# A change to a kernel

A Trainium2 kernel in Tile. Each change is traced through the code before it is run; then its result is given, and at the end why.

## The inputs

From the reference program:

~~~python
D_MODEL = 1024
BATCH = 1
SEQ = 1024
DEPTH = 2
DEC_BATCH = 8
DEC_SEQ = 8
PAST_LEN = 8192
PAGE_SIZE = 128
N_MIXERS = 2
N_CONV_LAYERS = (DEPTH + 1) // 2
N_SSM_LAYERS = DEPTH // 2
CONV_WIDTH = 31
GROUP_SIZE = 16
N_GROUPS = D_MODEL // GROUP_SIZE
STATE_DIM = 64
D_FF = int(math.ceil(8 * D_MODEL / 3 / 256)) * 256
EPS = 1e-6
DT_MIN = 1e-3
DT_MAX = 1e-1
kernel_name = "hybrid_conformer_conv_s5_decoder_step"
~~~

The reference program's inputs, by name, type and shape:

~~~text
x_prompt: float32 [1, 1024, 1024]
x_sample: float32 [8, 8, 1024]
cache_conv: float32 [1, 8, 30, 1024]
state_ssm_re: float32 [1, 8, 64, 64]
state_ssm_im: float32 [1, 8, 64, 64]
norm_mix: float32 [2, 1024]
norm_ffn: float32 [2, 1024]
norm_final: float32 [1024]
conv_w_pw1: float32 [1, 1024, 2048]
conv_b_pw1: float32 [1, 2048]
conv_w_dw: float32 [1, 31, 1024]
conv_b_dw: float32 [1, 1024]
conv_ln_g: float32 [1, 1024]
conv_ln_b: float32 [1, 1024]
conv_w_pw2: float32 [1, 1024, 1024]
ssm_lam_re: float32 [1, 64, 64]
ssm_lam_im: float32 [1, 64, 64]
ssm_log_dt: float32 [1, 64]
ssm_b_re: float32 [1, 64, 64, 16]
ssm_b_im: float32 [1, 64, 64, 16]
ssm_c_re: float32 [1, 64, 16, 64]
ssm_c_im: float32 [1, 64, 16, 64]
ssm_d: float32 [1, 1024]
ssm_w_glu: float32 [1, 1024, 2048]
ssm_b_glu: float32 [1, 2048]
ffn_w_gate: float32 [2, 1024, 2816]
ffn_w_up: float32 [2, 1024, 2816]
ffn_w_down: float32 [2, 2816, 1024]
~~~

## The kernel

This version passes the check below. Parts that the changes do not touch are left out, as marked.

~~~python
import math
from contextlib import ExitStack, contextmanager, nullcontext
import concourse.bass as bass
import concourse.tile as tile
from concourse import mybir
from concourse._compat import with_exitstack
F32 = mybir.dt.float32
F32R = mybir.dt.float32r
I32 = mybir.dt.int32
AF = mybir.ActivationFunctionType
ALU = mybir.AluOpType
P = 128
D = 1024
NFB = D // P
SEQ = 1024
NB, NS = 8, 8
L = 8
NCK = SEQ // L
NCOL = NB + NCK
NT = L * NCOL
# ... lines 21 to 27 left out
YLAG = 2
LAG = 2
LATE = 4
G, C, PS = 64, 16, 64
GF = P // C
GU = GF // 2
# ... lines 34 to 37 left out
TB = 68
CH = ((0, 408), (408, 408), (816, 272))
HT, QT = NT // 2, NT // 4
NPR, NKP = NFF // 2, NFB // 2
K_GM0, K_GF0, K_GM1, K_GF1, K_GFIN = 0, 8, 16, 24, 32
# ... lines 43 to 45 left out
K_GREP = K_DREP + G
K_BREP = K_GREP + G
# ... lines 48 to 53 left out
NK = K_RJ + P + L
@with_exitstack
def decoder_kernel(ctx: ExitStack, tc: tile.TileContext, A):
    nc = tc.nc
    V, S, PE, GP, SP = nc.vector, nc.scalar, nc.tensor, nc.gpsimd, nc.sync
    cpool = ctx.enter_context(tc.tile_pool(name="cpool", bufs=1))
# ... lines 60 to 64 left out
    dram = ctx.enter_context(tc.tile_pool(name="dram", bufs=1, space=bass.MemoryType.DRAM))
    cst = cpool.tile([P, NK], F32, name="cst")
    ident = cst[:, K_ID : K_ID + P]
    ones = cpool.tile([P, P], F32, name="ones")
    GP.memset(ones, 1.0)
    def big(name, dt=F32):
        return bpool.tile([P, NT], dt, tag="big", name=name)
    def claim(t):
        GP.memset(t[:, :1], 0.0)
    @contextmanager
    def later(n):
        at = tc.cur_priority
        tc.cur_priority = at + n
        yield
        tc.cur_priority = at
    def col(k, i=0):
        return cst[:, k + i : k + i + 1]
    def mm_bank(name):
        return psum.tile([P, 512], F32, tag="mm", name=name)
    def aux_bank(name):
        return paux.tile([P, 512], F32, tag="aux", name=name)
    def banks(name):
        return [mm_bank(f"{name}_{i}") for i in range(3)]
    def fetch_weight(src, name):
        w = wpool.tile([P, D], F32, tag="w", name=name, bufs=3)
        SP.dma_start(w, src)
        return w, name
    def split_weight(w, name, behind=None, ordered=False):
        wh = wpool.tile([P, D], F32R, tag="wg", name=f"{name}h", bufs=6)
# ... lines 94 to 96 left out
        wl = wpool.tile([P, D], F32R, tag="wg", name=f"{name}l", bufs=6)
        with tc.issue_after(behind.ins) if behind else nullcontext():
            V.tensor_sub(wl, w, wh.bitcast(F32))
        return wh, wl
    def load_weight(src, name, behind=None):
        return split_weight(*fetch_weight(src, name), behind)
    def product(ps, w, wcols, x, first, last, chunks=range(len(CH))):
        wh, wl = w[0][:, wcols], w[1][:, wcols]
        for i, (a, b) in enumerate(((wh, x[0]), (wh, x[1]), (wl, x[0]))):
            for c in chunks:
                o, n = CH[c]
                PE.matmul(ps[c][:, :n], a, b[:, o : o + n], start=first and i == 0, stop=last and i == 2)
    def kcols(k):
        return slice(k * P, (k + 1) * P)
    def split_scaled(x, gain, name):
        h = big(f"{name}h", F32R)
        tc.keep_in_program_order(S.activation(h, x, AF.Copy, scale=gain))
        lo = big(f"{name}l", F32R)
        V.scalar_tensor_tensor(lo, x, gain, h.bitcast(F32), op0=ALU.mult, op1=ALU.subtract)
        return h, lo
    def split(x, name):
        h = big(f"{name}h", F32R)
        S.activation(h, x, AF.Copy)
        lo = big(f"{name}l", F32R)
        V.tensor_sub(lo, x, h.bitcast(F32))
        return h, lo
    class sums:
        mm = out = root = dg = None
    def feature_sum(accs, o, n, scale, add, name):
        nb = n // TB
        ps = aux_bank(f"{name}ps")
        for c in range(nb):
            b = o + c * TB
            for i, acc in enumerate(accs):
                sums.mm = PE.matmul(
                    ps[:TB, c : c + 1], acc[:, b : b + TB], ones[:, 0:1], start=i == 0, stop=i == len(accs) - 1
                )
# ... lines 134 to 150 stand in the diff
                E.tensor_mul(q, q, t)
        return q
    def diagonal(q, o, n, name, place=big, E=V):
        dg = place(f"{name}dg")
        nb = n // TB
        sums.dg = E.tensor_mul(
            dg[:TB, :n].rearrange("p (c t) -> p c t", t=TB),
            ident[:TB, :TB].unsqueeze(1).to_broadcast([TB, nb, TB]),
            q[:, :nb].unsqueeze(2).to_broadcast([TB, nb, TB]),
        )
        return dg
    def spread(q, out, o, n, name, place=big, at=0, E=V):
        dg = diagonal(q, o, n, name, place, E)
        for i, (co, cn) in enumerate(CH):
            if o <= co < o + n:
                ps = aux_bank(f"{name}p{i}")
                PE.matmul(ps[:, :cn], ones[:TB], dg[:TB, co - o : co - o + cn], start=True, stop=True)
                S.activation(out[:, co - at : co - at + cn], ps[:, :cn], AF.Copy)
    def spread_steps(q, ps, o, n, name, E):
        dg = diagonal(q, o, n, name, E=E)
        for j in range(o // NCOL, (o + n) // NCOL):
            PE.matmul(
                ps[:, :NCOL],
                cst[:TB, K_RJ + L - j : K_RJ + L - j + P],
                dg[:TB, j * NCOL - o : (j + 1) * NCOL - o],
                start=o == HT and j == o // NCOL,
                stop=o == QT and j == (o + n) // NCOL - 1,
            )
    class SquareSum:
# ... lines 180 to 182 left out
        def add(self, x, fb, o=0, n=NT):
            c = slice(o, o + n)
            E = GP if self.pool(fb, o) else V
            if self.acc is None:
# ... lines 187 to 191 left out
            else:
                self.k += 1
                t = self.piece(f"{self.name}sq{self.k}")
                S.activation(t[:, :n], x[:, c], AF.Square)
                self.last = E.tensor_add(acc, acc, t[:, :n])
        def inv(self, o, n, E=V):
            nm = f"{self.name}_{o}"
            return inv_sqrt(feature_sum([self.acc], o, n, 1.0 / D, EPS, nm), nm, E)
    xt = []
    SP.dma_start(cst[:, :K_GFIN], A["cst"][:, :K_GFIN])
    first_w = []
    for fb in range(NFB):
        t = big(f"x{fb}")
        SP.dma_start(t, A["xT"][fb * P : (fb + 1) * P])
        xt.append(t)
        if fb < 2:
            first_w.append(fetch_weight(A["pw1"][fb * NFB], f"p{'vg'[fb]}0"))
    SP.dma_start(cst[:, K_GFIN:], A["cst"][:, K_GFIN:])
    silu = spool.tile([P, 1], F32, tag="silu", name="silu", bufs=1)
    GP.memset(silu, 0.0)
    S.activation(silu, silu, AF.Copy)
    xn = []
    for fb in range(NFB):
        xn.append(split_scaled(xt[fb], col(K_GM0, fb), f"c{fb}"))
# ... lines 216 to 218 left out
    for fb in (0, 1, 3, 5, 2, 4, 6, 7):
        t = accs[0] if fb == 2 else accs[1] if fb == 0 else big(f"r0sq{fb}")
        if fb in (0, 1, 3):
# ... lines 222 to 224 left out
        if fb in (1, 3, 5):
# ... lines 226 to 232 left out
    dg = big("rsdg")
# ... lines 234 to 236 left out
    prev = cpool.tile([TB, NT // TB], F32, name="prev")
    V.tensor_copy(prev, q)
    ssm = {}
    def ssm_parameters():
# ... lines 241 to 281 left out
        V.tensor_scalar(q, q, magic, None, op0=ALU.subtract)
# ... lines 283 to 296 left out
        V.tensor_scalar(fh, fh, 768.0, None, op0=ALU.subtract)
# ... lines 298 to 304 left out
        for lv in range(NLV):
            V.tensor_scalar(tr[:, lv * G : (lv + 1) * G], fh, float(L << lv), None, op0=ALU.mult)
        V.tensor_scalar(tq, tr, magic, None, op0=ALU.add)
        V.tensor_scalar(tq, tq, magic, None, op0=ALU.subtract)
        V.tensor_sub(tr, tr, tq)
        for lv in range(NLV):
            t = tr[:, lv * G : (lv + 1) * G]
            V.scalar_tensor_tensor(t, fl, float(L << lv), t, op0=ALU.mult, op1=ALU.add)
        V.tensor_scalar(tq, tr, magic, None, op0=ALU.add)
        V.tensor_scalar(tq, tq, magic, None, op0=ALU.subtract)
# ... lines 315 to 331 left out
        V.tensor_scalar(zsf, zsf, col(K_SIG), None, op0=ALU.mult)
# ... lines 333 to 336 left out
        V.tensor_scalar(nr, ar, 1.0, None, op0=ALU.subtract)
# ... lines 338 to 349 left out
        V.tensor_scalar(t1, cfi, col(K_KI), None, op0=ALU.mult)
        V.scalar_tensor_tensor(kcr, cfr, col(K_KR), t1, op0=ALU.mult, op1=ALU.add)
        V.tensor_scalar(t1, cfr, col(K_KI), None, op0=ALU.mult)
        V.scalar_tensor_tensor(kci, cfi, col(K_KR), t1, op0=ALU.mult, op1=ALU.subtract)
# ... lines 354 to 378 left out
        for nm in ("v1", "w1", "tt", "tc", "ts"):
            ssm[nm] = [dram.tile([P, D], F32, name=f"st_{nm}{fb}") for fb in range(NFB)]
# ... lines 381 to 396 left out
    def ssm_tables(pool, u):
        fb, half = u // 2, u % 2
        g0 = u * GU
        gs = slice(g0, g0 + GU)
# ... lines 401 to 434 left out
        shape = [P, GU, C, L + 1]
# ... lines 436 to 453 left out
        ps = aux_bank(f"kr{u}")
# ... lines 455 to 465 left out
        tv = tt[:, :512].rearrange("p (gc i) -> p gc i", i=L)
        V.tensor_scalar(tv, kv, col(K_MJ, 0), None, op0=ALU.mult)
# ... lines 468 to 472 left out
    def rotations(fb):
        gs = slice(fb * GF, (fb + 1) * GF)
        tcos, tsin, t1 = [big(f"rot{fb}_{i}") for i in range(3)]
        cv, sv, tmp = [t[:, :D].rearrange("p (g n) -> p g n", n=NCK) for t in (tcos, tsin, t1)]
        GP.tensor_copy(cv[:, :, 0], ssm["zc"][:, 0, gs])
        GP.tensor_copy(sv[:, :, 0], ssm["zs"][:, 0, gs])
        for lv in range(NLV):
            k = 1 << lv
            shp = [P, GF, k]
            ck = ssm["zc"][:, lv, gs].unsqueeze(2).to_broadcast(shp)
            sk = ssm["zs"][:, lv, gs].unsqueeze(2).to_broadcast(shp)
            c0, s0 = cv[:, :, :k], sv[:, :, :k]
            c1, s1 = cv[:, :, k : 2 * k], sv[:, :, k : 2 * k]
            ta = tmp[:, :, :k]
            GP.tensor_mul(c1, c0, ck)
            GP.tensor_mul(ta, s0, sk)
            GP.tensor_sub(c1, c1, ta)
            GP.tensor_mul(s1, s0, ck)
            GP.tensor_mul(ta, c0, sk)
            GP.tensor_add(s1, s1, ta)
        SP.dma_start(ssm["tc"][fb], tcos[:, :D])
        SP.dma_start(ssm["ts"][fb], tsin[:, :D])
# ... lines 495 to 512 left out
    def operand(out, n, spec, get, E, temp, EL=V):
# ... lines 514 to 520 left out
    def halfprod(ps, a, ac, an, b, first, last, subs=(0, 1), at=0):
        for i, (ah, bh) in enumerate(((0, 0), (0, 1), (1, 0))):
            for s in subs:
                bo = bh * HT + s * QT
                mm = PE.matmul(
# ... lines 526 to 534 left out
    class Mixed:
# ... lines 536 to 539 left out
        def temp(self, nm=""):
# ... lines 541 to 559 left out
        def combine(self, i, p):
# ... lines 561 to 564 left out
            E = V if p == NKP - 1 or p % 2 and i != 4 else GP
# ... lines 566 to 574 left out
        def after(self, i, last):
# ... lines 576 to 592 left out
    def ffn_up(layer, name, mixed, tp, temp, extra=None):
# ... lines 594 to 603 left out
        def seven(q, *works, first=False):
# ... lines 605 to 619 left out
            for i, share in shares.items():
                if first:
                    mixed.before(i)
                for (kind, c, done), raw in zip(works, raws):
                    nm = f"{name}{kind}{q}"
                    g = wpool.tile([P, D], F32R, tag="wg", name=f"{nm}a{i}", bufs=6)
                    operand(
                        g, 512, ASUM[i], raw.get, GP,
                        lambda: tp.tile([P, 512], F32, tag="ws", name=f"{nm}s{i}", bufs=2),
# ... lines 629 to 631 left out
                    for p in range(NKP):
                        mm = halfprod(ps, g, p * P, 512, comb[i, p], p == 0, p == NKP - 1)
                    for w, sign, begin, last in share:
                        for s in range(2):
# ... lines 636 to 638 left out
                            else:
                                evac = (V.tensor_add if sign > 0 else V.tensor_sub)(t, t, m)
# ... lines 641 to 649 left out
        for q in range(NPR):
            t0, t1 = big(f"{name}t{q}_0"), big(f"{name}t{q}_1")
            c = {"11": t0[:, :HT], "12": t0[:, HT:], "21": t1[:, :HT], "22": t1[:, HT:]}
            def gated(w):
                o = (int(w[1]) - 1) * HT
                r = mixed.ratio[:, o : o + HT]
                E = V if q == 0 and w == "21" else GP
# ... lines 657 to 662 left out
            if q > 0:
                evac = seven(q, gate)
# ... lines 665 to 673 left out
            else:
                evac = seven(q, up)
# ... lines 676 to 681 left out
    def ffn_down(layer, name, on_chunk, on_block, before_last, ws, bg, bs):
# ... lines 683 to 712 left out
        def operands(i, p):
            last = i == order[-1]
# ... lines 715 to 717 left out
                ga = wpool.tile([P, D], F32R, tag="wg", name=f"{name}da{i}_{p}", bufs=6)
# ... lines 719 to 722 left out
            nm = f"{name}d{i}_{p}"
            operand(
                ga, 512, ASUM[i], lambda w: raw("a", w, p, i), GP,
                lambda: ws.tile([P, 512], F32, tag="ws", name=f"{nm}s", bufs=2),
# ... lines 727 to 742 left out
        def done(j, w, o=None, n=HT):
# ... lines 744 to 801 left out
        for p in range(NPR):
            if p >= len(ops):
                ops.append(operands(i, p))
            for j in range(NJ):
                mm = halfprod([bank[j]], ops[p][0], j * P, 512, ops[p][1], p == 0, p == NPR - 1, (0,))
# ... lines 807 to 811 left out
        def end(j, s):
# ... lines 813 to 820 left out
        for j in range(NJ):
            with tc.issue_after(sums.mm.ins) if j == NJ - 1 else nullcontext():
                for p in range(NPR):
                    mm = halfprod([bank[j]], ops[p][0], j * P, 512, ops[p][1], p == 0, p == NPR - 1, (1,), 1)
# ... lines 825 to 842 left out
    yt, ln = [], {}
    with tc.tile_pool(name="conv", bufs=2) as cv:
        def pointwise(fb):
            if fb == 0:
                wv, wg = first_w
            else:
                wv = load_weight(A["pw1"][fb], f"pv{fb}", added if fb == 1 else ln["first"])
                wg = load_weight(A["pw1"][NFB + fb], f"pg{fb}", ln["first"])
            pv, pg = banks(f"pv{fb}"), banks(f"pg{fb}")
            if fb == 0:
                for k in range(NFB):
                    product(pv, wv, kcols(k), xn[k], k == 0, k == NFB - 1)
                    with tc.issue_after(summed.ins) if k == NFB - 2 else nullcontext():
                        product(pg, wg, kcols(k), xn[k], k == 0, k == NFB - 1)
            else:
                for p, w in ((pv, wv), (pg, wg)):
# ... lines 859 to 861 left out
            for p, (o, n) in zip(pv, CH):
                V.tensor_mul(v[:, o : o + n], p[:, :n], rs[:, o : o + n])
            for p, (o, n) in zip(pg, CH):
                m = V.tensor_mul(sg[:, o : o + n], p[:, :n], rs[:, o : o + n])
            ln.setdefault("first", m)
            S.activation(sg, sg, AF.Sigmoid, bias=col(K_B1G, fb))
            V.scalar_tensor_tensor(v, v, col(K_B1V, fb), sg, op0=ALU.add, op1=ALU.mult)
            return v
        def toeplitz(wr, fb, q):
            shp = [P, 2 * NM, C, L]
            t = cv.tile(shp, F32, tag="tz", name=f"tz{fb}_{q}", bufs=3)
            with tc.issue_after(squared.ins) if fb == 0 else nullcontext():
                ln["toeplitz", q] = (V if fb >= NFB - 2 and q % 2 else GP).tensor_mul(
                    t,
                    wr[:, q * 2 * NM : (q + 1) * 2 * NM].unsqueeze(2).to_broadcast(shp),
                    cst[:, K_MC : K_MC + C].unsqueeze(1).unsqueeze(3).to_broadcast(shp),
                )
            return t
        def relayout(fb, v):
            f0 = slice(fb * P, (fb + 1) * P)
            vj = v.rearrange("p (j n) -> p j n", n=NCOL)
            vs = dram.tile([P, L, NCK], F32, name=f"vs{fb}")
            SP.dma_start(vs, vj[:, :, NB:])
            u = big(f"u{fb}")
            uv = u[:, : GF * (PADC + NCK)].rearrange("p (g n) -> p g n", g=GF)
            GP.memset(uv[:, :, :PADC], 0.0)
            SP.dma_start(uv[:, :, PADC:], vs.rearrange("(g c) j n -> (c j) g n", g=GF))
            tail = cv.tile([P, L, 4], F32, tag="tail", name=f"tail{fb}")
            V.tensor_copy(tail, vj[:, :, NCOL - 4 :])
            SP.dma_start(A["vtail"][f0], tail)
            win = cv.tile([P, NB, WIN], F32, tag="win", name=f"win{fb}")
            SP.dma_start(win, A["cache"][f0])
            V.tensor_copy(win[:, :, HIST:].rearrange("p b j -> p j b"), vj[:, :, :NB])
            SP.dma_start(A["vwin"][f0], win)
            y = big(f"y{fb}")
            ysm = y.rearrange("p (j n) -> p j n", n=NCOL)[:, :, :NB].rearrange("p j b -> p b j")
            part = cv.tile([P, 2, NB, NS], F32, tag="part", name=f"part{fb}")
            for k in range(W):
                acc, x, tap = part[:, k % 2], win[:, :, k : k + NS], col(K_TAP, fb * W + k)
                if k < 2:
                    with tc.issue_after(ln["first"].ins) if fb < 2 else nullcontext():
                        V.tensor_scalar(acc, x, tap, None, op0=ALU.mult)
                else:
                    V.scalar_tensor_tensor(acc, x, tap, acc, op0=ALU.mult, op1=ALU.add)
            V.tensor_add(ysm, part[:, 0], part[:, 1])
            wr = cv.tile([P, GF * NM, L], F32, tag="wr", name=f"wr{fb}")
            SP.dma_start(wr, A["wrep"][fb])
            return uv, wr, y
        def depthwise(fb, uv, wr, y):
            yu = big(f"yu{fb}")
            yuv = yu[:, : GF * NCK].rearrange("p (g n) -> p g n", g=GF)
            ys = dram.tile([P, L, NCK], F32, name=f"ys{fb}")
            for h in range(2):
                ps = aux_bank(f"dw{fb}_{h}")
                for g in range(GU):
                    if g % 2 == 0:
                        tz = toeplitz(wr, fb, h * 2 + g // 2)
                    for m in range(NM):
                        PE.matmul(
                            ps[:, g * P : (g + 1) * P],
                            tz[:, (g % 2) * NM + m].rearrange("p c i -> p (c i)"),
                            uv[:, h * GU + g, PADC - m : PADC - m + NCK],
                            start=m == 0,
                            stop=m == NM - 1,
                        )
                if fb < NFB - LATE:
                    evac = S.activation(yu[:, h * 512 : (h + 1) * 512], ps, AF.Copy)
                else:
                    for g in range(GU):
                        b = K_BREP + (fb - (NFB - LATE)) * GF + h * GU + g
                        gc = slice(g * NCK, (g + 1) * NCK)
                        evac = S.activation(
                            yuv[:, h * GU + g], ps[:, gc], AF.Identity, bias=cst[:, b : b + 1]
                        )
                    late_moments(fb, h, yuv[:, h * GU : (h + 1) * GU])
                hp = slice(h * PS, (h + 1) * PS)
                SP.dma_start(
                    ys[hp].rearrange("(g c) i n -> (c i) g n", g=GU), yuv[:, h * GU : (h + 1) * GU]
                )
                SP.dma_start(y.rearrange("p (j n) -> p j n", n=NCOL)[hp, :, NB:], ys[hp])
            return evac
        def prepare_late():
            dg = diagonal(ln["m"], 0, NT, "ls", E=GP)
            ps = aux_bank("ls")
            for j in range(L):
                PE.matmul(
                    ps[:, :NCOL],
                    cst[:TB, K_RJ + L - j : K_RJ + L - j + P],
                    dg[:TB, j * NCOL : (j + 1) * NCOL],
                    start=j == 0,
                    stop=j == L - 1,
                )
            ln["steps"] = big("cs")[:, :NCOL]
            S.activation(ln["steps"], ps[:, :NCOL], AF.Copy)
        def late_samples(fb):
            def sample(t):
                return t.rearrange("p (j n) -> p j n", n=NCOL)[:, :, :NB]
            y = sample(staged[fb][2])
            V.scalar_tensor_tensor(y, y, col(K_BDW, fb), sample(ln["c"]), op0=ALU.add, op1=ALU.subtract)
            sq = cv.tile([P, L, NB], F32, tag="lsq", name=f"lsq{fb}", bufs=1)
            S.activation(sq, y, AF.Square)
            for acc, x in (("s", y), ("q", sq)):
                V.tensor_add(sample(ln[acc]), sample(ln[acc]), x)
        def late_moments(fb, h, y):
            first, last = fb == NFB - LATE and h == 0, fb == NFB - 1 and h == 1
            both = big(f"late{fb}_{h}")
            t, sq = both[:, : GU * NCOL], both[:, GU * NCOL :]
            tv = t.rearrange("p (g n) -> p g n", g=GU)
            GP.memset(tv[:, :, :NB], 0.0)
            V.tensor_sub(tv[:, :, NB:], y, ln["steps"][:, NB:].unsqueeze(1).to_broadcast([P, GU, NCK]))
            S.activation(sq, t, AF.Square)
            if first:
                ln["late"] = both
            elif not last:
                V.tensor_add(ln["late"], ln["late"], both)
            if fb < NFB - 1:
                return
            if not last:
                nb = NT // TB
                ln["whole"] = mm_bank("ln")
                for i, x in enumerate((ln["s"], ln["q"])):
                    for k in range(nb):
                        at = i * nb + k
                        PE.matmul(
                            ln["whole"][:TB, at : at + 1],
                            x[:, k * TB : (k + 1) * TB],
                            ones[:, 0:1],
                            start=True,
                            stop=True,
                        )
                ln["sums"] = [[mm_bank(f"late{s}_{i}") for i in range(2)] for s in range(2)]
                both = ln["late"]
            for s, banks in enumerate(ln["sums"]):
# ... lines 995 to 1001 stand in the diff
                            start=not last and g == 0,
                            stop=last and g == GU - 1,
                        )
        def moments(fb):
            bias = col(K_BDW, fb)
            if fb < NFB - LATE:
                if fb == 0:
                    ln["s"] = big("lnsum")
                    V.tensor_scalar(ln["s"], yt[0], bias, None, op0=ALU.add)
                else:
                    V.scalar_tensor_tensor(ln["s"], yt[fb], bias, ln["s"], op0=ALU.add, op1=ALU.add)
                if fb < NFB - LATE - 1:
                    return
                ln["c"], ln["q"] = big("lnc"), big("lnsq")
                ln["m"] = feature_sum([ln["s"]], 0, NT, 2.0 / D, 0.0, "lc")
                spread(ln["m"], ln["c"], 0, NT, "lc")
                prepare_late()
                V.scalar_tensor_tensor(ln["s"], ln["c"], -float(NFB - LATE), ln["s"], op0=ALU.mult, op1=ALU.add)
                for k in range(fb + 1):
                    deviations(k)
            elif fb < NFB - 2:
                late_deviations(fb)
        def late_deviations(fb, o=0, n=NT):
            y, c = [t[:, o : o + n].rearrange("p (j n) -> p j n", n=NCOL)[:, :, NB:] for t in (yt[fb], ln["c"])]
            V.tensor_sub(y, y, c)
        def deviations(fb):
            V.scalar_tensor_tensor(yt[fb], yt[fb], col(K_BDW, fb), ln["c"], op0=ALU.add, op1=ALU.subtract)
            if fb == 0:
                S.activation(ln["q"], yt[fb], AF.Square)
            else:
                t = big(f"lnd{fb}")
                S.activation(t, yt[fb], AF.Square)
                V.tensor_add(ln["q"], ln["q"], t)
        staged = []
        for fb in range(NFB + LAG):
            if fb == 1:
                with later(400):
                    ssm_parameters()
            if 4 <= fb < 6:
                if fb == 4:
                    transpose_powers()
                replicate_powers((fb - 4) * C // 2, C // 2)
            if fb < NFB:
                staged.append(relayout(fb, pointwise(fb)))
            if 2 <= fb < NFB:
                rotations(fb - 2)
            if fb >= LAG:
                k = fb - LAG
                if k == NFB - LATE:
                    moments(k - 1)
                    for i in range(k, fb):
                        late_samples(i)
                if NFB - LATE <= k and fb < NFB:
                    late_samples(fb)
                evac = depthwise(k, *staged[k])
                yt.append(staged[k][2])
                if k > 0 and k != NFB - LATE:
                    with tc.issue_after(evac.ins):
                        moments(k - 1)
    with tc.tile_pool(name="lnp", bufs=2) as lp:
        def chunk_tile(tag, name, bufs=2):
# ... lines 1063 to 1068 stand in the diff
        tc.keep_in_program_order(S.activation(silu, silu, AF.Silu))
        for t, late in zip((sm, var), ln["sums"]):
# ... lines 1071 to 1097 stand in the diff
                if fb > 1:
                    with tc.issue_after(last[fb % 2].ins):
                        if fb >= NFB - 2:
                            late_deviations(fb, o, n)
                        V.tensor_mul(y, y, lr[:, :n])
                else:
                    V.tensor_mul(y, y, lr[:, :n])
                last[fb % 2] = V.tensor_sub(y, y, lm[:, :n])
                S.activation(y, y, AF.Silu, bias=col(K_LNB, fb), scale=col(K_LNG, fb))
# ... lines 1107 to 1123 stand in the diff
    with ExitStack() as st:
        tab, mix = [st.enter_context(tc.tile_pool(name=nm, bufs=2)) for nm in ("tab", "mix0")]
        ahead = 3
        p2w = [load_weight(A["pw2"][fb], f"pw2_{fb}") for fb in range(ahead)]
        p2p = [[None] * len(CH) for _ in range(ahead)]
        for ci in range(len(CH)):
            for fb in range(ahead):
                p2p[fb][ci] = mm_bank(f"p2_{fb}_{ci}")
            for k in range(NFB):
                for fb in range(ahead):
                    product(p2p[fb], p2w[fb], kcols(k), yn[k], k == 0, k == NFB - 1, (ci,))
# ... lines 1135 to 1146 stand in the diff
        for fb in range(ahead, NFB):
            t = xt[fb]
            w = load_weight(A["pw2"][fb], f"pw2_{fb}")
            ps = banks(f"p2_{fb}")
            for k in range(NFB):
                product(ps, w, kcols(k), yn[k], k == 0, k == NFB - 1)
            for p, (o, n) in zip(ps, CH):
                V.tensor_add(t[:, o : o + n], t[:, o : o + n], p[:, :n])
# ... lines 1155 to 1164 stand in the diff
        fb = turn[at]
        stash[fb] = {}
        for nm in ("v1", "w1", "tt", "tc", "ts"):
            if at >= 3 and nm in ("tc", "ts") or at == 1 and nm in ("tt", "tc", "ts"):
                t = wpool.tile([P, D], F32, tag="wg", name=f"ld_{nm}{fb}", bufs=6)
            elif at == 1:
                t = wpool.tile([P, D], F32, tag="w", name=f"ld_{nm}{fb}", bufs=3)
            else:
                t = big(f"ld_{nm}{fb}")
            SP.dma_start(t[:, :D], ssm[nm][fb])
            stash[fb][nm] = t
    hs = [dram.tile([P, L, NCOL], F32, name=f"hs{fb}") for fb in range(NFB)]
    rsu = cpool.tile([P, NCOL], F32, name="rsu")
    step_ps = []
    def store_x(fb, o, n):
        js = slice(o // NCOL, (o + n) // NCOL)
        SP.dma_start(hs[fb][:, js], xt[fb][:, o : o + n].rearrange("p (j n) -> p j n", n=NCOL))
    def step_scales(ss, o, n):
        E = V if o < HT else GP
        q = ss.inv(o, n, E)
        yield
        if not step_ps:
            step_ps.append(aux_bank("steps"))
        spread_steps(q, step_ps[0], o, n, f"steps{o}", E)
        V.tensor_copy(prev[:, o // TB : (o + n) // TB], q)
    with layer0:
        bg, bs = [layer0.enter_context(tc.tile_pool(name=nm, bufs=2)) for nm in ("bg0", "bs0")]
        ffn_down(0, "f0", step_scales, store_x, lambda: [load_stash(fb) for fb in range(2)], ws, bg, bs)
    su = {}
    def load_u(at):
        fb = turn[at]
        su[fb] = big(f"su{fb}").rearrange("p (g n) -> p g n", g=GF)
        return SP.dma_start(su[fb], hs[fb].rearrange("(g c) j n -> (c j) g n", g=GF))
    with tc.tile_pool(name="ssm", bufs=6) as sm:
        s0 = sm.tile([P, G, NB], F32, tag="s0", name="s0", bufs=1)
        pend = sm.tile([P, G, NB], F32, tag="pend", name="pend", bufs=1)
        fc = sm.tile([P, G], F32, tag="fc", name="fc", bufs=1)
        fs = sm.tile([P, G], F32, tag="fs", name="fs", bufs=1)
        def swapped(at):
            fb = turn[at]
            if at == 0:
                for h in range(2):
                    x = su[fb][:, h * GU : (h + 1) * GU]
                    V.tensor_mul(x, x, step_ps[0][:, :NCOL].unsqueeze(1).to_broadcast([P, GU, NCOL]))
                V.tensor_copy(rsu, step_ps[0][:, :NCOL])
            else:
                GP.tensor_mul(su[fb], su[fb], rsu.unsqueeze(1).to_broadcast([P, GF, NCOL]))
# ... lines 1212 to 1222 left out
        def state_inputs(fb, hf):
            st, uv = stash[fb], su[fb]
            pst = aux_bank(f"pq{fb}_{hf}")
            p1 = [mm_bank(f"p1_{fb}_{hf}_{pr}") for pr in range(2)]
            halves[fb, hf] = p1, pst
            for k in range(GU):
# ... lines 1229 to 1233 left out
                PE.matmul(
                    pst[:, k * NCK : (k + 1) * NCK],
                    st["v1x"][:, gl].rearrange("p h q -> p (h q)"),
                    uv[:, gl, NB:],
# ... lines 1238 to 1240 left out
        def states(fb, hf):
            st = stash[fb]
            p1, pst = halves[fb, hf]
            g0 = fb * GF + hf * GU
            gs = slice(g0, g0 + GU)
# ... lines 1246 to 1248 left out
            rot, rt, cw = [sm.tile([P, 576], F32, tag="r", name=f"r{fb}_{hf}_{i}") for i in range(3)]
# ... lines 1250 to 1252 left out
            cwv = cw[:, : GU * (NCOL + 1)].rearrange("p (g n) -> p g n", g=GU)
            swv = sw[:, : GU * (NCOL + 1)].rearrange("p (g n) -> p g n", g=GU)
            for pr in range(2):
                p1v = p1[pr][:, : 2 * NCOL].rearrange("p (g n) -> p g n", g=2)
                q = slice(pr * 2, pr * 2 + 2)
                V.tensor_mul(rotv[:, q], p1v[:, :, NB:], cosv[:, q])
                S.activation(pend[:, g0 + pr * 2 : g0 + pr * 2 + 2], p1v[:, :, :NB], AF.Copy)
            V.tensor_mul(rt[:, :512], pst, st["ts"][:, o : o + 512])
            V.tensor_add(rot[:, :512], rot[:, :512], rt[:, :512])
            for k in range(GU):
                V.tensor_tensor_scan(
                    rtv[:, k],
                    ssm["m8"][:, g0 + k : g0 + k + 1].to_broadcast([P, NCK]),
# ... lines 1266 to 1270 left out
            S.activation(cwv[:, :, :NB], s0[:, gs], AF.Copy)
            V.memset(cwv[:, :, NB : NB + 1], 0.0)
            V.memset(swv[:, :, : NB + 1], 0.0)
            V.tensor_mul(cwv[:, :, NB + 1 :], rtv, cosv)
            turned = V.tensor_mul(swv[:, :, NB + 1 :], rtv, sinv)
            S.activation(fc[:, gs], cwv[:, :, NCOL], AF.Copy)
            S.activation(fs[:, gs], swv[:, :, NCOL], AF.Copy)
            halves[fb, hf] = cwv, swv
            return turned
        def outputs(fb, hf, yu):
            st, uv = stash[fb], su[fb]
            cwv, swv = halves.pop((fb, hf))
            for pr in range(2):
                py = (mm_bank if pr == 0 else aux_bank)(f"py{fb}_{hf}_{pr}")
                pyv = py[:, : 2 * NCOL].rearrange("p (g n) -> p g n", g=2)
                for i in range(2):
                    k = pr * 2 + i
                    gl = hf * GU + k
                    gc = slice(gl * P, (gl + 1) * P)
                    PE.matmul(pyv[:, i], st["tt"][:, gc], uv[:, gl], start=True, stop=False)
                    PE.matmul(pyv[:, i], st["w1"][:, gc], cwv[:, k, :NCOL], start=False, stop=False)
                    PE.matmul(pyv[:, i], st["w1s"][:, gc], swv[:, k, :NCOL], start=False, stop=True)
                gl = hf * GU + pr * 2
                S.activation(yu[:, gl * NCOL : (gl + 2) * NCOL], py[:, : 2 * NCOL], AF.Gelu_apprx_tanh)
        gs = [dram.tile([P, L, NCOL], F32, name=f"gs{fb}") for fb in range(NFB)]
        def store_y(fb, yu):
# ... lines 1297 to 1304 stand in the diff
            GP.tensor_sub(lo, y, h.bitcast(F32))
            return h, lo
        first = load_u(0)
        swapped(0)
        with tc.issue_after(first.ins):
            load_u(1)
            SP.dma_start(s0, A["s0"])
            wg0 = fetch_weight(A["glu"][NFB], "gg0")
        swapped(1)
        wg0 = split_weight(*wg0)
        pg0 = banks("gg0")
        state_inputs(turn[0], 0)
        yn = {}
        for at, fb in enumerate(turn):
            if at + 2 < NFB:
# ... lines 1320 to 1326 stand in the diff
                if hf == 0:
                    state_inputs(fb, 1)
                elif at + 1 < NFB:
                    state_inputs(turn[at + 1], 0)
                outputs(fb, hf, yu)
            store_y(fb, yu)
            if at + 2 < NFB:
                swapped(at + 2)
            if at > 0:
                yn[turn[at - 1]] = halved(turn[at - 1], y)
# ... lines 1337 to 1343 stand in the diff
        V.tensor_add(fx, fx, fc)
        SP.dma_start(A["stp"], fx)
        s0x = sm.tile([P, G, NB], F32, tag="s0x", name="s0x", bufs=1)
        SP.dma_start(s0x, A["s0x"])
        shp = [P, G, NB]
        with tc.issue_after(turned.ins):
            V.tensor_mul(s0, s0, ssm["p8"].unsqueeze(2).to_broadcast(shp))
            V.tensor_mul(s0x, s0x, ssm["q8"].unsqueeze(2).to_broadcast(shp))
        V.tensor_add(s0, s0, s0x)
        V.tensor_add(s0, s0, pend)
        SP.dma_start(A["sts"], s0)
    layer1 = ExitStack()
    ws = layer1.enter_context(tc.tile_pool(name="ws1", bufs=2))
    with ExitStack() as st:
        up, mix = [st.enter_context(tc.tile_pool(name=nm, bufs=2)) for nm in ("up1", "mix1")]
        xt = []
        for fb in range(NFB):
# ... lines 1361 to 1371 stand in the diff
                    product(p, w, kcols(k), yn[k], k == turn[0], k == turn[-1])
            part(pv, wv, turn[:done])
            part(pg, wg, turn[done:])
            part(pv, wv, turn[done:])
            sg = big(f"gs_{fb}")
            for p, (o, n) in zip(pg, CH):
                S.activation(sg[:, o : o + n], p[:, :n], AF.Sigmoid, bias=col(K_BGG, fb))
            for p, (o, n) in zip(pv, CH):
                V.scalar_tensor_tensor(
                    sg[:, o : o + n], p[:, :n], col(K_BGV, fb), sg[:, o : o + n], op0=ALU.add, op1=ALU.mult
                )
            V.tensor_add(xt[fb], xt[fb], sg)
            if fb == 0:
                scale1 = big("scale1")
                spread(prev, scale1, 0, NT, "scale1")
                mixed = Mixed(1, K_GF1, "f1", scale1, mix, (0, 1, 2, 3))
            mixed.feed(fb)
        ffn_up(1, "f1", mixed, ws, lambda: up.tile([P, HT], F32, tag="u0", name="u0", bufs=6))
    def finish(ss, o, n):
        rs = big(f"fin{o}r")
        claim(rs)
        q = ss.inv(o, n)
        yield
        def place(nm):
            return fin.tile([P, HT], F32, tag="bs", name=nm, bufs=2)
        dg = diagonal(q, o, n, f"fin{o}", place)
        ps = aux_bank(f"fin{o}")
        PE.matmul(ps[:, :n], ones[:TB], dg[:TB, :n], start=True, stop=True)
        S.activation(rs[:, :n], ps[:, :n], AF.Copy)
        share = {HT: 4, HT + QT: NFB, 0: 5}.get(o, 1)
        w = 4 if o >= HT else 2
        yield
        for fb0 in range(0, NFB, w):
            y = big(f"o{fb0}_{o}")[:, : w * n].rearrange("p (f n) -> p f n", f=w)
            for k in range(w):
                fb = fb0 + k
                if fb < share:
                    S.activation(y[:, k], xt[fb][:, o : o + n], AF.Copy, scale=col(K_GFIN, fb))
                    GP.tensor_mul(y[:, k], y[:, k], rs[:, :n])
                else:
                    V.scalar_tensor_tensor(
                        y[:, k], xt[fb][:, o : o + n], col(K_GFIN, fb), rs[:, :n], op0=ALU.mult, op1=ALU.mult
                    )
            out = A["yT"][fb0 * P : (fb0 + w) * P, o : o + n].rearrange("(f p) n -> p f n", p=P)
            SP.dma_start(out, y)
            yield
    with layer1:
        bg, fin = [layer1.enter_context(tc.tile_pool(name=nm, bufs=2)) for nm in ("bg1", "bs1")]
        ffn_down(1, "f1", finish, None, None, ws, bg, fin)
_OUT = {
    "yT": (D, NT),
    "vtail": (D, L, 4),
    "vwin": (D, NB, WIN),
    "stp": (P, G),
    "sts": (P, G, NB),
}
def _layout(i):
# ... lines 1429 to 1431 left out
    xp = i["x_prompt"][0].reshape(NCK, L, D).transpose(2, 1, 0)
    xs = i["x_sample"].transpose(2, 1, 0)
    a["xT"] = np.concatenate([xs, xp], axis=2).reshape(D, NT)
    def blocks(w):
        k, n = w.shape
# ... lines 1437 to 1452 left out
    cst = np.zeros((P, NK), f32)
# ... lines 1454 to 1469 left out
        return np.repeat(v.reshape(G, C).T, L, axis=0)
# ... lines 1471 to 1526 left out
    for k, shape in _OUT.items():
# ... lines 1528 to 1533 left out
~~~

## The check

Each version is built for the chip and then run in the instruction-level simulator with its race detector on. The run must end, and the outputs must be finite and agree with the reference within bounds. A version can fail by a data race, a semaphore race, a deadlock, NaN or inf, wrong values, a read of memory that it has not written, or a refusal by the build. The simulator fills memory that was never written with NaN and refuses most reads of bytes that still belong to an earlier tile. Tile gives a tile its slot at its first write; tiles of one tag take their slots in the order in which the code first writes them, while other ready work may be reordered; a deadlock over slots is found when the kernel is built.

## Change 1, to the kernel above

~~~diff
--- before.py
+++ after.py
@@ -134,17 +134,15 @@
         s = spool.tile([TB, nb], F32, tag="st", name=f"{name}s", bufs=8)
         sums.out = V.tensor_scalar(s, ps[:TB, :nb], scale, add, op0=ALU.mult, op1=ALU.add)
         return s
-    def inv_sqrt(s, name, E=V, between=lambda: None):
+    def inv_sqrt(s, name, E=V):
         sh = list(s.shape)
         q, t = [spool.tile(sh, F32, tag="st", name=f"{name}{i}", bufs=8) for i in "qt"]
         V.tensor_scalar(q.bitcast(I32), s.bitcast(I32), -0.5, float(0x5F3759DF), op0=ALU.mult, op1=ALU.add)
         for _ in range(3):
             E.tensor_mul(t, q, s)
-            between()
             if E is V:
                 V.scalar_tensor_tensor(t, t, -0.5, q, op0=ALU.mult, op1=ALU.mult)
                 sums.root = V.scalar_tensor_tensor(q, t, 1.5, q, op0=ALU.add, op1=ALU.mult)
-                between()
             else:
                 E.tensor_mul(t, t, q)
                 E.tensor_scalar(t, t, -0.5, 1.5, op0=ALU.mult, op1=ALU.add)
@@ -995,7 +993,7 @@
                 for i in range(2):
                     for g in range(GU):
                         o = (s * GU + g) * NCOL + i * TB
-                        PE.matmul(
+                        ln["mm"] = PE.matmul(
                             banks[i][:TB, :L],
                             both[:, o : o + TB],
                             cst[:, K_MJ : K_MJ + L],
@@ -1063,6 +1061,9 @@
             return lp.tile([P, CH[0][1]], F32, tag=tag, name=name, bufs=bufs)
         nb = NT // TB
         ps = ln["whole"]
+        scale0 = big("scale0")
+        with tc.issue_after(ln["toeplitz", 2].ins), tc.issue_after(ln["mm"].ins):
+            spread(prev, scale0, 0, NT, "scale0", E=GP)
         sm, var = [lp.tile([TB, nb], F32, tag="ls", name=f"ls{i}", bufs=2) for i in range(2)]
         V.tensor_scalar(sm, ps[:TB, :nb], 1.0 / D, None, op0=ALU.mult)
         V.tensor_scalar(var, ps[:TB, nb : 2 * nb], 1.0 / D, EPS, op0=ALU.mult, op1=ALU.add)
@@ -1071,27 +1072,25 @@
             tv = t.rearrange("p (j i) -> p i j", i=2)
             for i in range(2):
                 V.scalar_tensor_tensor(tv[:, i], late[i][:TB, :L], 1.0 / D, tv[:, i], op0=ALU.mult, op1=ALU.add)
-        def scales(o, n, var, sm, between):
-            sq = lp.tile(list(sm.shape), F32, tag="lm", name=f"lm{o}", bufs=2)
-            V.tensor_mul(sq, sm, sm)
-            V.tensor_sub(var, var, sq)
-            between()
-            q = inv_sqrt(var, f"lv{o}", between=between)
-            V.tensor_mul(sm, sm, q)
+        sq = lp.tile([TB, nb], F32, tag="lm", name="lm", bufs=1)
+        V.tensor_mul(sq, sm, sm)
+        V.tensor_sub(var, var, sq)
+        root = inv_sqrt(var, "lv")
+        V.tensor_mul(sm, sm, root)
+        def scales(o, n):
             out = []
-            for nm, t in (("r", q), ("m", sm)):
+            for nm, t in (("r", root), ("m", sm)):
                 out.append(chunk_tile(f"ln{nm}", f"ln{nm}{o}", 2))
-                spread(t, out[-1], o, n, f"l{nm}{o}", lambda x: chunk_tile("dg", x), o)
+                b = t[:, o // TB : (o + n) // TB]
+                spread(b, out[-1], o, n, f"l{nm}{o}", lambda x: chunk_tile("dg", x), o)
             return out
-        with tc.issue_after(ln["toeplitz", 2].ins):
-            for fb in range(NFB - 2, NFB):
-                rotations(fb)
         yn = [(big(f"n{fb}h", F32R), big(f"n{fb}l", F32R)) for fb in range(NFB)]
         def apply(o, n, lr, lm):
             c = slice(o, o + n)
             def low(fb):
                 h, lo = yn[fb]
-                V.tensor_sub(lo[:, c], yt[fb][:, c], h[:, c].bitcast(F32))
+                E = GP if fb % 2 else V
+                lows[E] = E.tensor_sub(lo[:, c], yt[fb][:, c], h[:, c].bitcast(F32))
             last = [None, None]
             for fb in range(NFB):
                 y = yt[fb][:, c]
@@ -1107,17 +1106,18 @@
                 S.activation(yn[fb][0][:, c], y, AF.Copy)
                 if fb > 0:
                     low(fb - 1)
-                yield
             low(NFB - 1)
-        work = iter(())
-        for o, n in CH:
-            b = slice(o // TB, (o + n) // TB)
-            pair = scales(o, n, var[:, b], sm[:, b], lambda: next(work, None))
-            for _ in work:
-                pass
-            work = apply(o, n, *pair)
-        for _ in work:
-            pass
+        lows = {}
+        pairs = []
+        for i, (o, n) in enumerate(CH):
+            if i < 2:
+                pairs.append(scales(*CH[i]))
+            apply(o, n, *pairs[i])
+            if i == 0:
+                pairs.append(scales(*CH[2]))
+        with tc.issue_after(lows[GP].ins):
+            for fb in range(NFB - 2, NFB):
+                rotations(fb)
     xt = []
     layer0 = ExitStack()
     ws = layer0.enter_context(tc.tile_pool(name="ws0", bufs=2))
@@ -1135,12 +1135,10 @@
             if ci == 0:
                 for fb in range(NFB):
                     xt.append(big(f"xr{fb}"))
-                    SP.dma_start(xt[fb], A["xT"][fb * P : (fb + 1) * P])
+                    loaded = SP.dma_start(xt[fb], A["xT"][fb * P : (fb + 1) * P])
             for fb in range(ahead):
                 o, n = CH[ci]
                 V.tensor_add(xt[fb][:, o : o + n], xt[fb][:, o : o + n], p2p[fb][ci][:, :n])
-        scale0 = big("scale0")
-        spread(prev, scale0, 0, NT, "scale0")
         mixed = Mixed(0, K_GF0, "f0", scale0, mix, (0, 1, 2))
         for fb in range(ahead):
             mixed.feed(fb)
@@ -1155,10 +1153,11 @@
             mixed.feed(fb)
         def tables(f, after):
             if TU <= f < NU + TU:
-                with tc.issue_after(after.ins):
+                with tc.issue_after(after.ins), tc.issue_after(loaded.ins):
                     for _ in ssm_tables(tab, f - TU):
                         pass
-        ffn_up(0, "f0", mixed, ws, lambda: tab.tile([P, 576], F32, tag="b", name="u0", bufs=5)[:, :HT], tables)
+        with tc.issue_after(loaded.ins):
+            ffn_up(0, "f0", mixed, ws, lambda: tab.tile([P, 576], F32, tag="b", name="u0", bufs=5)[:, :HT], tables)
     stash = {}
     turn = [*range(1, NFB, 2), *range(0, NFB, 2)]
     def load_stash(at):
@@ -1297,8 +1296,7 @@
             S.dma_start(gs[fb].rearrange("(g c) i n -> (c i) g n", g=GF), yu.rearrange("p (g n) -> p g n", g=GF))
         def load_y(fb):
             y = big(f"sy{fb}")
-            SP.dma_start(y.rearrange("p (j n) -> p j n", j=L), gs[fb])
-            return y
+            return y, SP.dma_start(y.rearrange("p (j n) -> p j n", j=L), gs[fb])
         def halved(fb, y):
             h, lo = big(f"g{fb}h", F32R), big(f"g{fb}l", F32R)
             S.activation(h, y, AF.Copy)
@@ -1320,7 +1318,7 @@
                 load_u(at + 2)
                 load_stash(at + 2)
             if at > 0:
-                y = load_y(turn[at - 1])
+                y, _ = load_y(turn[at - 1])
             yu = big(f"syu{fb}")
             for hf in range(2):
                 turned = states(fb, hf)
@@ -1337,7 +1335,8 @@
             if at >= YLAG:
                 k = turn[at - YLAG]
                 product(pg0, wg0, kcols(k), yn[k], at == YLAG, False)
-        yn[turn[-1]] = halved(turn[-1], load_y(turn[-1]))
+        y, loaded = load_y(turn[-1])
+        yn[turn[-1]] = halved(turn[-1], y)
         fx = sm.tile([P, G], F32, tag="fx", name="fx", bufs=1)
         for i in range(2):
             V.tensor_copy(fx[i * PS : (i + 1) * PS], fs[(1 - i) * PS : (2 - i) * PS])
@@ -1361,11 +1360,12 @@
             t = big(f"xg{fb}")
             SP.dma_start(t, hs[fb].rearrange("p j n -> p (j n)"))
             xt.append(t)
-            wv = load_weight(A["glu"][fb], f"gv{fb}")
-            if fb == 0:
-                wg, pg, done = wg0, pg0, NFB - YLAG
-            else:
-                wg, pg, done = load_weight(A["glu"][NFB + fb], f"gg{fb}"), banks(f"gg{fb}"), 0
+            with tc.issue_after(loaded.ins) if fb == 1 else nullcontext():
+                wv = load_weight(A["glu"][fb], f"gv{fb}")
+                if fb == 0:
+                    wg, pg, done = wg0, pg0, NFB - YLAG
+                else:
+                    wg, pg, done = load_weight(A["glu"][NFB + fb], f"gg{fb}"), banks(f"gg{fb}"), 0
             pv = banks(f"gv{fb}")
             def part(p, w, ks):
                 for k in ks:
~~~

### Trace

1. The hunks, in order.
- `inv_sqrt` loses the `between` callback; pool tag "st" unchanged.
- The late matmul handle is kept as `ln["mm"]`; the instruction is unchanged.
- `scale0 = big("scale0")` and its `spread` move to the head of the "lnp" block, with `E=GP`; tags "big" and "aux".
- `scales` is split: `sq`, `root`, `sm` are computed once over [68, 16]; `scales(o, n)` slices them; tags "lm", "st", "lnr", "lnm", "dg". The last two `rotations` leave; `low` alternates V and GP.
- `apply` stops being a generator; a new loop orders `scales` and `apply`; `rotations(6)`, `rotations(7)` follow, behind `lows[GP]`.
- The `xr` load is named `loaded`; the old `scale0` spread goes.
- `ssm_tables` and `ffn_up` are issued after `loaded`.
- `load_y` returns a pair; both callers unpack it; `loaded` is rebound.
- GLU weight loads of `fb == 1` are issued after the new `loaded`.

2. Removing `between`. The callback only advanced `work`. The other printed caller, `SquareSum.inv`, passes `(…, nm, E)`, which fits the new signature. A caller in the left-out lines 226 to 236 is not printed.

3. The moved `spread(prev, scale0, 0, NT, "scale0", E=GP)`. Is `prev` written? `V.tensor_copy(prev, q)` stands before the conv block, and its rewrite in `step_scales` comes later, so the values equal those of the old position. Only `diagonal` runs on E: `dg[:68, :1088]`, `ident` and `prev` are all SBUF, legal for GP. The PSUM evacuation stays `S.activation(out[...], ps[:, :cn], AF.Copy)`. The edge to `ln["toeplitz", 2]`: q = 2 is even, so that handle is a GP instruction traced earlier, and `ln["mm"]` is an earlier matmul. Both edges point backwards in trace order, so neither closes a cycle alone. `ln["whole"]` and `ln["sums"]` are "mm" banks; the spread takes "aux" banks, released by its own copies. `scale0` now holds one "big" slot through the layer norm; the pool's depth is in left-out lines, so that total cannot be formed.

4. Whole-width statistics. NT = 8·136 = 1088, nb = 16. `sm`, `var`, `sq`, `q`, `t` are [68, 16] fp32, 64 bytes per partition. Slices: chunk 0 is columns 0:6, chunk 1 is 408//68 = 6 to 12, chunk 2 is 12 to 1088//68 = 16. `diagonal` reads `q[:, :nb]` with nb = 6, 6, 4, matching. All ops are elementwise per column, so the values are those of the per-chunk form. `spread(..., o, n, ..., at=o)` writes `out[:, 0:cn]` for the one chunk with `o <= co < o + n`.

5. The new loop, by hand.
- i = 0: `i < 2`, `pairs = [scales(CH[0])]`. `apply(0, 408, *pairs[0])`. Then `i == 0`: `pairs = [S0, S2]`, where S2 is `scales(*CH[2])`.
- i = 1: `i < 2`, `pairs.append(scales(*CH[1]))` gives `[S0, S2, S1]`. `apply(408, 408, *pairs[1])` receives S2.
- i = 2: `apply(816, 272, *pairs[2])` receives S1.

So the list index and the chunk disagree for i = 1 and i = 2.

6. What does chunk 1 read? S2's tiles come from `chunk_tile`, shape `[P, CH[0][1]]` = [128, 408]. For o = 816, n = 272 the spread's only write is `S.activation(out[:, co - at : co - at + cn], ...)` with co − at = 0, cn = 272: columns 0:272. `apply` with n = 408 runs `V.tensor_mul(y, y, lr[:, :n])`, reading `lnr816[:, :408]`, and `V.tensor_sub(y, y, lm[:, :n])` on `lnm816[:, :408]`. Columns 272:408, bytes 1088 to 1632 per partition, are never written under those names. No other line writes `lnr816` or `lnm816`.

7. Does a slot deadlock stop the build first? Tags "lnr" and "lnm" have 2 slots each. First writes in trace order: `lnr0` (slot A), `lnr816` (slot B), `lnr408` (needs A). Slot A is released after `apply` of chunk 0, whose V work depends on `lnr0`, `lnm0` and `yt`, not on S1. `lnr408` is first read in i = 2. Tag "dg", 2 slots: each `dg` is read by one matmul and released once an aux bank is there. No cycle over these tags.

8. What lies in columns 272:408 of slot B? Allocation order makes `lnr816` the second tile of its tag, so slot B has had no earlier "lnr" tenant. The "lnp" pool opens right after the "conv" pool closes, so those bytes are either an earlier pool tile's or never written; the placement is not printed. In the first case the simulator refuses the read as bytes of an earlier tile. In the second the read is of unwritten memory, filled with NaN. In both, the first event is `V.tensor_mul(y, y, lr[:, :408])` for fb = 0 at o = 408 reading unwritten columns. Chunk 2 reads `lnr408[:, :272]`, fully written but with the statistics of tokens 408 to 679 applied to tokens 816 to 1087, and columns 0:272 of chunk 1 get chunk 2's statistics: wrong values, met only at the final comparison.

9. `low` on GP. `lo`, `yt[fb]`, `h.bitcast(F32)` are SBUF "big" tiles, so the rule that GpSimd has no PSUM access is not touched. The output dtype float32r on GP is the form of `GP.tensor_sub(lo, y, h.bitcast(F32))` in `halved`. `lows = {}` is bound before the first `apply` call. `lows[GP]` ends as `low(7)` of chunk 2, and `rotations(6)`, `rotations(7)` queue behind it; they read `ssm["zc"]`, `ssm["zs"]`, written by `ssm_parameters`, and `ssm["tc"]`, `ssm["ts"]` are read only in `load_stash`, traced later. Their "big" tiles, three for each call, are now taken while sixteen `yn` tiles live; the count is open as in step 3.

10. `loaded` in layer 0 is the DMA of `xr7`, on SP. `issue_after` adds an edge from later SP instructions of `ffn_up` to it. The `xr` loads were traced before those, and `tables` captures this `loaded` during `ffn_up`, before the rebinding. The edge constrains issue only; data waits remain Tile's.

11. `load_y`. `y, _ = load_y(...)` and `y, loaded = load_y(turn[-1])` both unpack the pair. The `fb == 1` weight loads wait for the issue of `sy6`'s load (turn ends at 6), which needs `gs[6]` and a "big" slot, neither produced by the GLU loop. `wg`, `pg`, `done` keep their values.

12. Weighing. The fault of steps 5 and 6 holds on every schedule: chunk 1 reads 408 columns of tiles written over 272. A slot deadlock on "big" at build time would come earlier but is only possible and rests on unprinted depths. The wrong pairing of statistics shows later than the bad read. NaN is the alternative if slot B covers untouched bytes and the read is let through. The forecast is a failure by reading memory not written under that tile, at `lr[:, :n]` in the second `apply`.

Verdict before the run: it reads memory that it has not written, or goes out of bounds (chance of passing: 2 in 100).

### Result

The version read memory that it had not written, or went out of bounds.

~~~text
RuntimeError: Attempt to read data for sbuf tensor lnr816_3395 (id: 280) accessed memory that's potentially conflicting with
  - part6_2485 (line 896, id: 190)
  - part7_2903 (line 896, id: 226)
~~~

## Trying a fix

Steps 5, 6 and 8 found this: `lnr816` is `pairs[1]`, read to 408 columns after a 272-column write. The message confirms the earlier-tenant branch: the tail meets conv tiles `part6` and `part7`. A repair must build chunk 1's pair second, keeping chunk 2's after `apply` 0.

~~~diff
--- before.py
+++ after.py
@@ -1109,8 +1109,6 @@
             low(NFB - 1)
         lows = {}
-        pairs = []
+        pairs = [scales(*CH[i]) for i in range(2)]
         for i, (o, n) in enumerate(CH):
-            if i < 2:
-                pairs.append(scales(*CH[i]))
             apply(o, n, *pairs[i])
             if i == 0:
~~~

The list becomes the pairs of chunks 0, 1, 2, so each `apply` reads exactly the width its own `spread` wrote, with its own statistics. The first two pairs fill both slots of "lnr" and "lnm"; the third waits for `apply` 0, which needs nothing from it, so those tags cannot deadlock. The open risk is the unprinted depth of "big", with `scale0` held early and the rotations late. That leaves a pass likely. Chance of passing: 84 in 100.

The patched version passed the check.

The patched loop makes `pairs[i]` belong to chunk i, and the check found nothing further to refuse; the patched version was not run on a chip, and no hunk was tested alone. This is a cure: only chunk 1's `scales` moves, ahead of `apply` 0. "A repair must build chunk 1's pair second" is false: selecting the pair by chunk in `apply` would also do.

## Why change 1 failed

The rule that decides the case is the simulator's: most reads are refused while their bytes still belong to an earlier tile. It comes from the check as printed. Before the change `apply(o, n, *pair)` took the pair that `scales` had built for the same `o, n`, so no read was wider than its write.

The code settles that a chip would be harmed (not run): stale bytes and another chunk's statistics would scale and shift `y`.

The trace in hindsight. Steps 5 and 6 decided it, and they hold. Step 8 left open whether the bytes were an earlier tile's or untouched; the message settles that they were an earlier tile's, so the NaN alternative of step 12 falls away. The failing version built and ran up to the refused read, which settles the "big" slot doubts of steps 3 and 9, the tag count of step 7 and the unprinted `inv_sqrt` caller of step 2; the patched version, with its own order of pairs, passed as well. Step 9 rested on left-out lines for the writer of `ssm["zc"]` and `ssm["zs"]`, and step 8 on unprinted pool placement.

To carry over. When a loop prepares tiles ahead and appends them to a list, write out the list trip by trip and check that the index used by the consumer names the same chunk. With chunks of unequal width, compare the columns written with the columns read.
